# A change to a kernel

A Trainium2 kernel in Tile. Each change is traced through the code before it is run; then its result is given, and at the end why.

## The inputs

From the reference program:

~~~python
D_MODEL = 1024
BATCH = 1
SEQ = 256
DEPTH = 1
GRID_W = 64
CTX_LEN = 256
N_HEADS = 8
HEAD_DIM = 64
ATT_W = N_HEADS * HEAD_DIM
WIN_H = 8
WIN_W = 16
POOL_WINDOWS = (2, 4, 8, 16)
POOL_GROUPS = 4
POOL_DIM = 128
POOL_W = POOL_GROUPS * POOL_DIM
PROJ_W = 3 * ATT_W + POOL_W + 2 * D_MODEL
SPLIT_POINTS = (ATT_W, 2 * ATT_W, 3 * ATT_W, 3 * ATT_W + POOL_W, 3 * ATT_W + POOL_W + D_MODEL)
N_GROUPS = 4
EXPERTS_PER_GROUP = 8
N_EXPERTS = N_GROUPS * EXPERTS_PER_GROUP
TOP_K_EXPERT = 2
D_EXPERT = 512
N_MOD = 6
DEEPNORM_ALPHA = (2.0 * DEPTH) ** 0.25
DEEPNORM_BETA = (8.0 * DEPTH) ** -0.25
LN_EPS = 1e-5
NEG_INF = -1e30
kernel_name = "hybrid_natten_pool_hmoe_dit"
~~~

The reference program's inputs, by name, type and shape:

~~~text
x: float32 [1, 256, 1024]
c: float32 [1, 1024]
ctx: float32 [1, 256, 1024]
c_ctx: float32 [1024]
ln_in_g: float32 [1024]
ln_in_b: float32 [1024]
w_mod: float32 [1, 1024, 6144]
b_mod: float32 [1, 6144]
w_in: float32 [1, 1024, 4096]
rpb: float32 [1, 8, 15, 31]
w_pool_grp: float32 [1, 4, 128, 128]
pool_scale: float32 [1, 512]
w_attn_proj: float32 [1, 512, 1024]
w_pool_proj: float32 [1, 512, 1024]
w_out: float32 [1, 1024, 1024]
ln1_g: float32 [1, 1024]
ln1_b: float32 [1, 1024]
w_router_group: float32 [1, 1024, 4]
b_router_group: float32 [1, 4]
w_router_expert: float32 [1, 1024, 32]
b_router_expert: float32 [1, 32]
w_expert_gate: float32 [1, 32, 1024, 512]
w_expert_up: float32 [1, 32, 1024, 512]
w_expert_down: float32 [1, 32, 512, 1024]
ln2_g: float32 [1, 1024]
ln2_b: float32 [1, 1024]
~~~

## The kernel

This version passes the check below. Parts that the changes do not touch are left out, as marked.

~~~python
from contextlib import ExitStack
import concourse.bass as bass
import concourse.tile as tile
from concourse import mybir
from concourse.bass import ds
from concourse._compat import with_exitstack
F32 = mybir.dt.float32
F32R = mybir.dt.float32r
BF = mybir.dt.bfloat16
I32 = mybir.dt.int32
AF = mybir.ActivationFunctionType
OP = mybir.AluOpType
AX = mybir.AxisListType
PSUM = bass.MemoryType.PSUM
D = 1024
KD = 8
T = 256
H = 8
NE = 32
FE = 512
CAP = 64
OV = 25
EG = 2
ALPHA = 2.0 ** 0.25
EPS = 1e-5
NEG = -1e30
WINS = (2, 4, 8, 16)
PIECES = ((0, 256, 512, 768, 1024), (0, 256, 512, 768, 1024))
@with_exitstack
def block_kernel(ctx, tc, x, cx, cols, rows, gate_bias, bands, w_mod, w_in, bias, w_grp, w_attn, w_pool, w_out,
                 w_rg, w_re, b_r, w_gate, w_up, w_down, out):
    nc = tc.nc
    P = 128
    keep = ctx.enter_context(tc.tile_pool(name="keep", bufs=1))
    longs = ExitStack()
    N = longs.enter_context(tc.tile_pool(name="N", bufs=1))
    ring = ctx.enter_context(tc.tile_pool(name="ring", bufs=8, side="right"))
    ps = ctx.enter_context(tc.tile_pool(name="ps", bufs=1, space=PSUM))
    V = nc.vector
    def acc(name):
        return ps.tile([P, 512], F32, tag="acc", bufs=4, name=name)
    def two(name):
        return ps.tile([P, 512], F32, tag="two", bufs=2, name=name)
    def tmpb(name):
        return ps.tile([P, 512], F32, tag="tmp", bufs=2, name=name)
    def big(shape, name):
        return ring.tile(shape, F32, tag="big", name=name)
    early = [True]
    def fx(ins):
        return tc.keep_in_program_order(ins) if early[0] else ins
    def split(hi, lo, src, low=None):
        fx(nc.scalar.copy(hi, src))
        fx((low or V).tensor_sub(lo, src, hi.bitcast(F32)))
    def mm3(o, ws, i0, ms, j0, start, stop):
        for n, (a, b) in enumerate(((0, 0), (0, 1), (1, 0))):
            nc.tensor.matmul(o, lhsT=ws[a][i0], rhs=ms[b][j0], start=start and n == 0, stop=stop and n == 2,
                             skip_group_check=True)
    def flat(t):
        return t.rearrange("p a b -> p (a b)")
    ALL = slice(None)
    colt = keep.tile([P, 84], F32, name="colt")
    nc.sync.dma_start(colt, cols)
    G_IN, B_IN, B_SH, B_SC, C_LAT, C_CTX, L1G, L1B, B_SH2, B_SC2, P_SC = range(0, 88, 8)
    ident = keep.tile([P, P], F32, name="ident")
    nc.gpsimd.memset(ident, 1.0)
    nc.gpsimd.affine_select(ident, ident, pattern=[[1, P]], compare_op=OP.is_equal, fill=0.0, base=0,
                            channel_multiplier=-1)
    epst = keep.tile([P, 1], F32, name="epst")
    nc.gpsimd.memset(epst, EPS)
    selc = N.tile([P, 2], F32, name="selc")
    nc.gpsimd.tensor_add(selc, ident[:, 0:2], ident[:, 32:34])
    nc.gpsimd.tensor_add(selc, selc, ident[:, 64:66])
    nc.gpsimd.tensor_add(selc, selc, ident[:, 96:98])
    ones = N.tile([P, P], F32, name="ones")
    nc.gpsimd.memset(ones, 1.0)
    onesb = N.tile([P, P], BF, name="onesb")
    nc.gpsimd.memset(onesb, 1.0)
    before = N.tile([P, P], BF, name="before")
    nc.gpsimd.affine_select(before, onesb, pattern=[[1, P]], compare_op=OP.is_gt, fill=0.0, base=0,
                            channel_multiplier=-1)
    iota = keep.tile([P, CAP], F32, name="iota")
    nc.gpsimd.iota(iota, pattern=[[1, CAP]], base=1, channel_multiplier=0, allow_small_or_imprecise_dtypes=True)
    zeros = N.tile([P, 256], F32, name="zeros")
    nc.gpsimd.memset(zeros, 0.0)
    rev = N.tile([P, NE], F32, name="rev")
    nc.gpsimd.iota(rev, pattern=[[-1, NE]], base=NE, channel_multiplier=0, allow_small_or_imprecise_dtypes=True)
    hrow = [N.tile([P, D], F32, name=f"hrow{i}") for i in range(2)]
    g2b = keep.tile([P, D], F32, name="g2b")
    sil = N.tile([P, KD, 32], F32, name="sil")
    kv = keep.tile([P, 8, 512], F32, tag="k16", name="kv")
    kT, vr = kv[:, 0:4, :], kv[:, 4:8, :]
    xbs = ExitStack()
    XB = xbs.enter_context(tc.tile_pool(name="XB", bufs=2))
    wss = ExitStack()
    W = wss.enter_context(tc.tile_pool(name="W", bufs=4))
    xas = ExitStack()
    XA = xas.enter_context(tc.tile_pool(name="XA", bufs=2))
    gts = ExitStack()
    G = gts.enter_context(tc.tile_pool(name="G", bufs=1))
    atts = ExitStack()
    Q = atts.enter_context(tc.tile_pool(name="Q", bufs=1))
    S1 = atts.enter_context(tc.tile_pool(name="S1", bufs=2))
    ctxs = ExitStack()
    C = ctxs.enter_context(tc.tile_pool(name="C", bufs=2))
    def x4(X, name, dt=F32):
        return X.tile([P, D], dt, tag="x4", bufs=2, name=name)
    def moments(src, name):
        st = keep.tile([P, 2, 6], F32, tag="st", bufs=2, name=name + "st")
        for i in range(2):
            V.bn_stats(st[:, i, :], src[i])
        mv = keep.tile([P, 4], F32, tag="mv", bufs=4, name=name + "mv")
        V.bn_aggr(mv[:, 0:2], flat(st))
        nc.scalar.activation(mv[:, 2:3], mv[:, 1:2], AF.Sqrt, bias=epst, scale=1.0)
        V.reciprocal(mv[:, 3:4], mv[:, 2:3])
        return mv
    def halves(t):
        return [t[:, 512 * j:512 * j + 512] for j in range(2)]
    V.memset(sil, 0.0)
    for j, c0 in enumerate((C_LAT, C_CTX)):
        with tc.high_priority():
            nc.scalar.activation(sil[:, :, j], colt[:, c0:c0 + 8], AF.Silu)
    mu4 = N.tile([P, 4], F32, name="mu4")
    with tc.high_priority():
        nc.scalar.activation(mu4[:, 0:1], epst, AF.Sqrt)
    w_in_k = w_in.rearrange("(k p) f -> p k f", p=P)
    w_mod_k = w_mod.rearrange("(k p) f -> p k f", p=P)
    wqs, wms = {}, {}
    def load_mod(k):
        wms[k] = big([P, KD, 2, P], f"wm{k}")
        for s in range(2):
            nc.sync.dma_start(wms[k][:, :, s, :], w_mod_k[:, :, D * s + P * k:D * s + P * k + P])
    def load_qk(k):
        if k % 2 == 0:
            wqs[k] = wqs[k + 1] = big([P, 2, D], f"wq{k}")
        nc.sync.dma_start(wqs[k][:, k % 2, :], w_in_k[:, k, 0:D])
    xn = []
    def load_x(i):
        t = x4((XA, XB)[i // 2], f"xn{i}")
        nc.sync.dma_start(t, (x if i < 2 else cx)[P * (i % 2):P * (i % 2) + P, :])
        xn.append(t)
    load_mod(0)
    for i in range(4):
        load_x(i)
    load_qk(0)
    def spread(i):
        st = keep.tile([P, 2, 6], F32, tag="st", bufs=2, name=f"x{i}st")
        for j, t in enumerate(halves(xn[i])):
            fx(V.bn_stats(st[:, j, :], t))
        mv = keep.tile([P, 4], F32, tag="mv", bufs=4, name=f"x{i}mv")
        fx(V.bn_aggr(mv[:, 0:2], flat(st)))
        fx(nc.scalar.activation(mv[:, 2:3], mv[:, 1:2], AF.Sqrt, bias=epst, scale=1.0))
        return mv
    def normalise(i, mv):
        fx(V.reciprocal(mv[:, 3:4], mv[:, 2:3]))
        if i % 2:
            fx(V.tensor_scalar(xn[i], xn[i], mv[:, 0:1], mv[:, 3:4], op0=OP.subtract, op1=OP.mult))
        else:
            fx(V.scalar_tensor_tensor(mv[:, 2:3], mv[:, 0:1], -1.0, mv[:, 3:4], op0=OP.mult, op1=OP.mult))
            fx(nc.scalar.activation(xn[i], xn[i], AF.Identity, bias=mv[:, 2:3], scale=mv[:, 3:4]))
    def wsplit(src, name, low=None):
        hi = W.tile([P, 512], F32R, tag="whi", name=name + "h")
        lo = W.tile([P, 512], F32R, tag="wlo", name=name + "l")
        split(hi, lo, src, low)
        return hi, lo
    hL = G.tile([P, 2, KD, 256], F32R, name="hL")
    hC = C.tile([P, 2, KD, 256], F32R, bufs=1, name="hC")
# ... lines 167 to 169 left out
    bst = Q.tile([P, H, 6, 64], F32, name="bst")
    qT = Q.tile([P, 4, 256], F32, name="qT")
    def modulation(k):
# ... lines 173 to 181 left out
        pms = C.tile([P, 2, P], F32, tag="pms", name=f"pms{k}")
        fx(V.tensor_copy(flat(pms), pm[:, 0:256]))
        return pm, pms
    def modulation_columns(k, pm, pms):
        for s in range(2):
            tc.keep_in_program_order(nc.tensor.matmul(pm[:, 256 + 2 * s:258 + 2 * s], lhsT=pms[:, s, :], rhs=selc, start=True, stop=True))
        mc = C.tile([P, 2, 2], F32, tag="mc", name=f"mc{k}")
        fx(V.tensor_scalar(mc[:, 0], pm[:, 256:258], colt[:, B_SH + k:B_SH + k + 1], None, op0=OP.add))
        fx(V.tensor_scalar(mc[:, 1], pm[:, 258:260], colt[:, B_SC + k:B_SC + k + 1], 1.0, op0=OP.add, op1=OP.add))
        sc = C.tile([P, 2, 2], F32, tag="sc", name=f"sc{k}")
        fx(V.scalar_tensor_tensor(sc[:, 0], mc[:, 1], colt[:, B_IN + k:B_IN + k + 1], mc[:, 0], op0=OP.mult,
                               op1=OP.add))
        fx(V.tensor_scalar(sc[:, 1], mc[:, 1], colt[:, G_IN + k:G_IN + k + 1], None, op0=OP.mult))
        return sc
    def turn_x(k, js):
        pt = tmpb(f"pt{k}{js[0]}")
        for i in range(2 * js[0], 2 * js[-1] + 2):
            nc.tensor.transpose(pt[:, P * i:P * i + P], xn[i][:, P * k:P * k + P], ident)
        return pt
    def modulate(k, sc, js, pt=None):
        pt = pt or turn_x(k, js)
        hm = C.tile([P, 512], F32, tag="hm", name=f"hm{k}{js[0]}")
        for j in js:
            hs = slice(256 * j, 256 * j + 256)
            fx(V.tensor_scalar(hm[:, hs], pt[:, hs], sc[:, 1, j:j + 1], sc[:, 0, j:j + 1], op0=OP.mult, op1=OP.add))
            split(hTs[j][0][:, k, :], hTs[j][1][:, k, :], hm[:, hs])
    def queries(k):
        ws = first.pop(0) if first else wsplit(wqs[k][:, k % 2, 0:512], f"wqs{k}")
        for m in range(4):
            mm3(qa[m // 2][:, 256 * (m % 2):256 * (m % 2) + 256], ws, (ALL, slice(P * m, P * m + P)),
                hTs[0], (ALL, k), k == 0 and m % 2 == 0, k == 7)
    def keys(k):
        ws = first.pop(0) if first else wsplit(wqs[k][:, k % 2, 512:1024], f"wks{k}")
        for m in range(4):
            for j in range(2):
                mm3(ka[m][:, 256 * j:256 * j + 256], ws, (ALL, slice(P * m, P * m + P)), hTs[j], (ALL, k),
                    k == 0 and j == 0, k == 7)
# ... lines 219 to 254 left out
    gin, bin_ = (N.tile([P, D], F32, tag=f"bc{i}", name=f"gb{i}") for i in range(2))
# ... lines 256 to 260 left out
    G2c = keep.tile([P, KD], F32, name="G2c")
    B2c = keep.tile([P, KD], F32, name="B2c")
    shc = N.tile([P, KD], F32, name="shc")
    scc = N.tile([P, KD], F32, name="scc")
    gbias = N.tile([P, 2, 256], F32, name="gbias")
# ... lines 266 to 268 left out
    def mod_sum(n, E=V):
# ... lines 270 to 272 left out
        if ms is None:
            ms = N.tile([P, 256], F32, tag="ms", bufs=2, name=f"ms{n}")
# ... lines 275 to 301 left out
        def cc(base):
            return colt[:, base + 2 * (n % 4):base + 2 * (n % 4) + 2]
# ... lines 304 to 310 left out
    def scores(n):
# ... lines 312 to 315 left out
        sb = S1.tile([P, 512], F32, tag="sb", bufs=4, name=f"sb{n}")
        mx = S1.tile([P, 8], F32, tag="mx", bufs=6, name=f"mx{n}")
# ... lines 318 to 325 left out
    def turn_p(n):
        sb = sbs.pop(n)
        pt = tmpb(f"ptt{n}")
        for j in range(4):
            nc.tensor.transpose(pt[:, P * j:P * j + P], sb[:, P * j:P * j + P], ident)
        t = S.tile([P, 4, P], F32, tag="pT", bufs=4, name=f"pT{n}")
        nc.scalar.copy(flat(t), pt)
        pTs[n] = t
# ... lines 334 to 336 left out
    g1b = N.tile([P, D], F32, tag="bc0", name="g1b")
# ... lines 338 to 353 left out
    S = scrs.enter_context(tc.tile_pool(name="S", bufs=2))
# ... lines 355 to 378 left out
    B = gts.enter_context(tc.tile_pool(name="B", bufs=1))
    ring2 = ctx.enter_context(tc.tile_pool(name="ring2", bufs=4, side="right"))
    wpa = keep.tile([P, 4, D], F32, tag="k16", name="wpa")
    band = big([P, 4, 2, 256], "band")
    nc.sync.dma_start(band, bands)
    ur = B.tile([P, 2, 512], F32, name="ur")
# ... lines 385 to 397 left out
    wgt = B.tile([P, 4, P], F32, name="wgt")
    nc.sync.dma_start(wgt, w_grp.rearrange("g i o -> i g o"))
    ypT = [x4(XB, f"ypT{i}", F32R).rearrange("p (k t) -> p k t", k=4) for i in range(2)]
    for g in range(4):
# ... lines 402 to 405 left out
        pd = B.tile([P, 256], F32, tag="pd", bufs=2, name=f"pd{g}")
# ... lines 407 to 409 left out
        py = B.tile([P, 256], F32, tag="pd", bufs=2, name=f"py{g}")
        nc.scalar.activation(py, pq[:, 0:256], AF.Copy, scale=colt[:, P_SC + g:P_SC + g + 1])
        split(ypT[0][:, g, :], ypT[1][:, g, :], py)
    sg = [ring2.tile([P, KD, 256], F32, tag="big2", name=f"sg{b}") for b in range(2)]
# ... lines 414 to 430 left out
    ring3 = ctx.enter_context(tc.tile_pool(name="ring3", bufs=3, side="right"))
    for b, w in enumerate((w_attn, w_pool)):
# ... lines 433 to 447 left out
        if b == 0:
            xas.close()
            ring5 = ctx.enter_context(tc.tile_pool(name="ring5", bufs=1, side="right"))
        if b == 1:
            mT = keep.tile([P, 2, KD, 256], F32R, tag="k16", name="mT")
# ... lines 453 to 473 left out
    rw = N.tile([P, D], F32, tag="bc1", name="rw")
# ... lines 475 to 481 left out
    gb = N.tile([P, 72], F32, name="gb")
    for i, t in enumerate((GW, BW)):
        V.tensor_reduce(gb[:, 36 * i:36 * i + 36], t.rearrange("p k e -> p e k"), axis=AX.X, op=OP.add)
    brow = N.tile([1, 36], F32, name="brow")
# ... lines 486 to 489 left out
    gbs = N.tile([P, 72], F32, name="gbs")
# ... lines 491 to 495 left out
    rst = [N.tile([P, 2, 6], F32, name=f"rst{i}") for i in range(2)]
    def logits(j, i):
        for k in range(4):
            nc.tensor.matmul(pls[i][:, 0:36], lhsT=rT[j][:, k, P * i:P * i + P], rhs=GW[:, 4 * j + k, :],
                             start=j == 0 and k == 0, stop=j == 1 and k == 3)
    for j in range(2):
        cs = slice(512 * j, 512 * j + 512)
        oa = [acc(f"oa{i}{j}") for i in range(2)]
        todo = []
        for k in range(KD):
# ... lines 506 to 516 left out
            else:
                todo.append((k, ws))
        for i in range(2):
            ts = slice(P * i, P * i + P)
            for k, ws in todo:
                mm3(oa[i], mT2, (ALL, k, ts), ws, (ALL, ALL), False, k == 7)
            h = hrow[i][:, cs]
            V.scalar_tensor_tensor(h, h, ALPHA, oa[i], op0=OP.mult, op1=OP.add)
            V.bn_stats(rst[i][:, j, :], h)
            pt = tmpb(f"pth{i}{j}")
            hv = h.rearrange("p (a q b) -> p a b q", a=2, b=2)
            for k in range(4):
                nc.tensor.transpose(pt[:, P * k:P * k + P], hv[:, k // 2, k % 2, :], ident)
            nc.scalar.copy(rT[j][:, :, ts], pt.rearrange("p (a b) -> p a b", a=4))
        if j == 0:
            for i in range(2):
                logits(0, i)
    wss.close()
    ring4 = ctx.enter_context(tc.tile_pool(name="ring4", bufs=2, side="right"))
# ... lines 536 to 539 left out
    ring6 = ctx.enter_context(tc.tile_pool(name="ring6", bufs=1, side="right"))
    lg = N.tile([P, 2, 36], F32, name="lg")
    hx = keep.tile([P, 2, 2, KD, P], F32R, tag="k16", name="hx")
    for i in range(2):
        mv = N.tile([P, 5], F32, name=f"rmv{i}")
        V.bn_aggr(mv[:, 0:2], flat(rst[i]))
        nc.scalar.activation(mv[:, 2:3], mv[:, 1:2], AF.Sqrt, bias=epst, scale=1.0)
        V.reciprocal(mv[:, 3:4], mv[:, 2:3])
        V.tensor_scalar(mv[:, 4:5], mv[:, 3:4], -1.0, None, op0=OP.mult)
        mvs.append(mv)
    for i in range(2):
        V.scalar_tensor_tensor(lg[:, i, :], gbs[:, 0:36], mvs[i][:, 0:1], pls[i][:, 0:36], op0=OP.mult, op1=OP.subtract)
        V.scalar_tensor_tensor(lg[:, i, :], lg[:, i, :], mvs[i][:, 4:5], gbs[:, 36:72], op0=OP.mult, op1=OP.add)
    for i in range(2):
        hv = [hx[:, a, i].rearrange("p (a b) q -> p a b q", a=4) for a in range(2)]
        z = N.tile([P, D], F32, tag=f"bc{i}", name=f"z{i}")
# ... lines 556 to 558 left out
        zv = z.rearrange("p (a q b) -> p a b q", a=4, b=2)
        n = 4 if i == 0 else 2
        nc.gpsimd.tensor_sub(hv[1][:, 0:n], zv[:, 0:n], hv[0][:, 0:n].bitcast(F32))
        if n < 4:
            rest = (hv[1][:, n:4], zv[:, n:4], hv[0][:, n:4].bitcast(F32))
    def rt(shape, name):
        return N.tile(shape, F32, name=name)
    def kt(shape, name):
        return keep.tile(shape, F32, name=name)
    def bc(a, n):
        return a.unsqueeze(2).to_broadcast([P, 2, n])
    def ttr(o, a, b, op, m):
        V.tensor_tensor_reduce(o, a, b, 1.0, -3.0e38, op, OP.max, m)
    g2 = []
    for j in range(2):
        pb = acc(f"pg{j}")
        for n, ms in sums[2 * j:2 * j + 2]:
            tc.keep_in_program_order(nc.tensor.matmul(pb[:, 256 * (n % 2):256 * (n % 2) + 256], lhsT=ones, rhs=ms, start=True, stop=True))
        g2.append(pb)
    warm = two("warm")
    for _ in range(3):
        tc.keep_in_program_order(nc.tensor.matmul(warm[0:36], lhsT=lg[:, 1, :], rhs=hrow[1][:, 0:512], start=True, stop=True))
    gm = rt([P, 2], "gm")
    V.tensor_reduce(gm, lg[:, :, 0:4], axis=AX.X, op=OP.max)
    g4 = rt([P, 2, 4], "g4")
    gx = rt([P, 2], "gx")
# ... lines 585 to 589 left out
    se = [rt([P, 2, NE], f"se{j}") for j in range(2)]
    mm = rt([P, 2, 2], "mm")
    for i in range(2):
        ttr(se[0][:, i].rearrange("p (g e) -> p g e", g=4), lg[:, i, 4:36].rearrange("p (g e) -> p g e", g=4),
            g4[:, i, :].unsqueeze(2).to_broadcast([P, 4, 8]), OP.add, mm[:, i, 0:1])
    eq = [rt([P, 2, NE], f"eq{j}") for j in range(2)]
    oh = [kt([P, 2, NE], f"oh{j}") for j in range(2)]
    ox = rt([P, 2, 2], "ox")
    asg = N.tile([P, 2, NE], BF, name="asg")
    for j in range(2):
        V.tensor_tensor(eq[j], se[j], bc(mm[:, :, j], NE), op=OP.is_equal)
        for i in range(2):
            ttr(eq[j][:, i], eq[j][:, i], rev, OP.mult, ox[:, i, j:j + 1])
        for i in range(2):
            if j == 0:
                V.tensor_scalar(oh[0][:, i], eq[0][:, i], ox[:, i, 0:1], -3.0e38, op0=OP.is_equal, op1=OP.mult)
            else:
                V.scalar_tensor_tensor(asg[:, i], eq[1][:, i], ox[:, i, 1:2], oh[0][:, i], op0=OP.is_equal,
                                       op1=OP.add)
        if j == 0:
            for i in range(2):
                ttr(se[1][:, i], se[0][:, i], oh[0][:, i], OP.add, mm[:, i, 1:2])
            for i in range(2):
                V.tensor_scalar(oh[0][:, i], eq[0][:, i], ox[:, i, 0:1], None, op0=OP.is_equal)
    for i in range(2):
        V.tensor_scalar(oh[1][:, i], eq[1][:, i], ox[:, i, 1:2], None, op0=OP.is_equal)
    E = nc.gpsimd
# ... lines 617 to 622 left out
    ee = kt([P, 2], "ee")
    E.tensor_sub(ee, mm[:, :, 1], mm[:, :, 0])
    nc.scalar.activation(ee, ee, AF.Exp)
    for j in range(2):
        nc.scalar.copy(g2b[:, 512 * j:512 * j + 512], g2[j])
    dn = kt([P, 2], "dn")
    E.tensor_mul(dn, ee, gs[:, :, 0])
# ... lines 630 to 633 left out
    comb = keep.tile([P, 2, NE], F32, name="comb")
    E.tensor_mul(comb, oh[0], bc(pw[:, :, 0], NE))
    E.tensor_mul(oh[1], oh[1], bc(pw[:, :, 1], NE))
    E.tensor_add(comb, comb, oh[1])
    pos = keep.tile([P, 2, NE], F32, name="pos")
    for i in range(2):
        pl = tmpb(f"pc_{i}")
        if i == 1:
            nc.tensor.matmul(pl[:, 0:NE], lhsT=onesb, rhs=asg[:, 0, :], start=True, stop=False)
        nc.tensor.matmul(pl[:, 0:NE], lhsT=before, rhs=asg[:, i, :], start=i == 0, stop=True)
        V.scalar_tensor_tensor(pos[:, i, :], pl[:, 0:NE], 1.0, asg[:, i, :], op0=OP.add, op1=OP.mult)
    pl = tmpb("pcnt")
    for i in range(2):
        nc.tensor.matmul(pl[:, 0:NE], lhsT=onesb, rhs=asg[:, i, :], start=i == 0, stop=i == 1)
    cnt = keep.tile([P, 1], I32, name="cnt")
    V.tensor_reduce(cnt, pl[:, 0:NE], axis=AX.X, op=OP.max)
    longs.close()
    M = ctx.enter_context(tc.tile_pool(name="M", bufs=2))
    ring7 = ctx.enter_context(tc.tile_pool(name="ring7", bufs=1, side="right"))
    pinned = [False]
    def pin(ins):
        return tc.keep_in_program_order(ins) if pinned[0] else ins
    def mm(*a, **k):
        return pin(nc.tensor.matmul(*a, **k))
    def tr(*a):
        return pin(nc.tensor.transpose(*a))
    def dispatch(n, posv, combv, io, tag):
        w = n * CAP
        OH = keep.tile([P, 2, EG * CAP], F32R, tag="OH", name="OH" + tag)[:, :, 0:w]
        OG = M.tile([P, 2, w], F32, tag="OG", name="OG" + tag)
        for i in range(2):
            o = OH[:, i, :].rearrange("p (e s) -> p e s", e=n)
            V.tensor_tensor(o, io.unsqueeze(1).to_broadcast([P, n, CAP]),
                            posv[:, i, :].unsqueeze(2).to_broadcast([P, n, CAP]), op=OP.is_equal)
        if tag == "d0":
            tc.keep_in_program_order(V.tensor_sub(*rest))
        xg = M.tile([P, KD, w], F32, tag="xg", name="xg" + tag)
        def step(k2):
            pd = tmpb("pd" + tag + str(k2))
            for kk in range(2):
                k = 2 * k2 + kk
                for a in range(4):
                    mm(pd[:, w * kk:w * kk + w], lhsT=hx[:, a % 2, a // 2, k, :],
                                     rhs=OH[:, a // 2, :], start=a == 0, stop=a == 3)
            for kk in range(2):
                k = 2 * k2 + kk
                src = pd[:, w * kk:w * kk + w]
                if kk:
                    nc.scalar.activation(xg[:, k, :], src, AF.Identity, bias=B2c[:, k:k + 1], scale=G2c[:, k:k + 1])
                else:
                    V.tensor_scalar(xg[:, k, :], src, G2c[:, k:k + 1], B2c[:, k:k + 1], op0=OP.mult, op1=OP.add)
            for i in range(2 if k2 == 3 else 0):
                o = OH[:, i, :].rearrange("p (e s) -> p e s", e=n)
                ins = V.tensor_tensor(OG[:, i, :].rearrange("p (e s) -> p e s", e=n), o.bitcast(F32),
                                      combv[:, i, :].unsqueeze(2).to_broadcast([P, n, CAP]), op=OP.mult)
                if tag == "d0":
                    tc.keep_in_program_order(ins)
        return xg, OG, step
    def gate_up(xg, c0, wgu, tag, mid=None):
        gu = two("gu" + tag).rearrange("p (a b) -> p a b", a=2)
        for k in range(KD):
            if mid:
                mid(k)
            w = wgu(k)
            for f in range(2):
                mm(gu[64 * f:64 * f + 64], lhsT=xg[:, k, c0:c0 + CAP],
                                 rhs=w[:, :, 256 * f:256 * f + 256], start=k == 0, stop=k == 7)
        si = M.tile([P, 256], F32, tag="si", bufs=1, name="si" + tag)
        nc.scalar.activation(si, gu[:, 0, :], AF.Silu)
        V.tensor_mul(si, gu[:, 1, :], si)
        return si
    def turn(si, tag):
        pt = tmpb("pat" + tag)
        for m in range(2):
            tr(pt[:, P * m:P * m + P], si[:, P * m:P * m + P], ident)
        aT = M.tile([P, 2, 2, CAP], F32, tag="aT", bufs=2, name="aT" + tag)
        nc.scalar.copy(aT.rearrange("p a b c -> p (a b c)"), pt[:, 0:256])
        return aT
    def down(aT, wd, ypt, par, tag):
        y = tmpb("y" + tag)
        for f in range(4):
            w = wd(f)
            for d in range(2):
                mm(y[64 * d:64 * d + 64], lhsT=aT[:, f % 2, f // 2, :],
                                 rhs=w[:, 512 * d:512 * d + 512], start=f == 0, stop=f == 3)
        yp = ypt()
        for d in range(2):
            V.tensor_mul(yp[64 * par:64 * par + 64, 512 * d:512 * d + 512], y[64 * d:64 * d + 64],
                         g2b[64 * d:64 * d + 64, 512 * d:512 * d + 512])
        return yp
    def spread_back(OG, c0, n, tag):
        po = tmpb("pot" + tag)
        for i in range(2):
            tr(po[0:n, P * i:P * i + P], OG[:, i, c0:c0 + n], ident)
        OT = M.tile([P, 256], F32, tag="OT", bufs=1, name="OT" + tag)
        V.tensor_copy(OT[0:n], po[0:n, 0:256])
        return OT
    r1, r2, r3, r4 = (ring, "big"), (ring2, "big2"), (ring3, "big3"), (ring4, "big4")
    order = [r2] * 2 + [r3] * 3 + [r1] * 4 + [r2] * 2 + [r1] * 4 + [r4] * 2 + [(ring6, "big6"), (ring7, "big7")]
    order.insert(5, (ring5, "big5"))
    slot = [0]
    def wtile(shape, name):
        r, t = order[slot[0] % 20]
        slot[0] += 1
        return r.tile(shape, F32, tag=t, name=name)
    def load_gate_up(e):
        ts = []
        for q in range(4):
            t = wtile([P, 2, 2, 512], f"wgu{e}_{q}")
            for s, w in enumerate((w_gate, w_up)):
                nc.sync.dma_start(t[:, s], w[e].rearrange("(a p b) f -> a p b f", a=4, b=2)[q])
            ts.append(t)
        return lambda k: ts[k // 2][:, :, k % 2, :]
    def load_down(e):
        ts = []
        for q in range(2):
            t = wtile([P, 2, D], f"wd{e}_{q}")
            wk = w_down[e].rearrange("(k p) f -> p k f", p=P)
            nc.sync.dma_start(t, wk[:, 2 * q:2 * q + 2, :])
            ts.append(t)
        return lambda f: ts[f // 2][:, f % 2, :]
    ya = [[acc(f"ya{i}{d}") for d in range(2)] for i in range(2)]
    def group(e0, n):
        es = slice(e0, e0 + n)
        return dispatch(n, pos[:, :, es], comb[:, :, es], iota, f"d{e0}")
    def overflow():
        with tc.For_i(0, NE, 1) as ev:
            pe = M.tile([P, 2, 2], F32, tag="pe", bufs=1, name="pe")
            V.tensor_copy(pe[:, 0, :].unsqueeze(2), pos[:, :, ds(ev, 1)])
            V.tensor_copy(pe[:, 1, :].unsqueeze(2), comb[:, :, ds(ev, 1)])
            def wgu(k):
                t = M.tile([P, 2, 512], F32, tag="yp", bufs=1, name=f"owg{k}")
                for s, w in enumerate((w_gate, w_up)):
                    nc.gpsimd.dma_start(t[:, s:s + 1, :],
                                      w[ds(ev, 1)].rearrange("o (a p b) f -> p (o a) b f", a=4, b=2)[:, k // 2, k % 2:k % 2 + 1, :])
                return t
            def wd(f):
                t = M.tile([P, 1, D], F32, tag="yp", bufs=1, name=f"owd{f}")
                nc.gpsimd.dma_start(t, w_down[ds(ev, 1)].rearrange("o (k p) f -> p (o k) f", p=P)[:, f:f + 1, :])
                return t[:, 0, :]
            for b in range(1, T // CAP):
                io = M.tile([P, CAP], F32, tag="io", bufs=1, name=f"io{b}")
                V.tensor_scalar(io, iota, float(CAP * b), None, op0=OP.add)
                xg, OG, step = dispatch(1, pe[:, 0, :].unsqueeze(2), pe[:, 1, :].unsqueeze(2), io, f"o{b}")
                si = gate_up(xg, 0, wgu, f"o{b}", lambda k: k % 2 or step(k // 2))
                yp = down(turn(si, f"o{b}"), wd, lambda: M.tile([P, D], F32, tag="yp", bufs=1, name=f"ypo{b}"), 0, f"o{b}")
                OT = spread_back(OG, 0, CAP, f"o{b}")
                for i in range(2):
                    for d in range(2):
                        cs = slice(512 * d, 512 * d + 512)
                        po = tmpb(f"po{b}{i}{d}")
                        mm(po, lhsT=OT[0:CAP, P * i:P * i + P], rhs=yp[0:CAP, cs], start=True,
                                         stop=True)
                        V.tensor_add(res[:, i, cs], res[:, i, cs], po)
    def two_rows(i, name):
        r, t = wtile([P, 2, D], name + "r"), wtile([P, 2, D], name)
        nc.sync.dma_start(r[0:1], rows[:, D * i:D * i + 2 * D])
        for j in range(2):
            for d in range(2):
                c = slice(512 * d, 512 * d + 512)
                nc.gpsimd.partition_broadcast(t[:, j, c], r[0:1, j, c])
        return t
    def first_residual():
        r = wtile([P, 2, D], "res")
        l1 = two_rows(2, "l1")
        for i in range(2):
            o = r[:, i]
            a, b = (hx[:, j, i].rearrange("p (a b) q -> p a b q", a=4).bitcast(F32) for j in range(2))
            V.tensor_add(o.rearrange("p (a q b) -> p a b q", a=4, b=2), a, b)
            V.scalar_tensor_tensor(o, o, ALPHA, l1[:, 0], op0=OP.mult, op1=OP.mult)
            V.scalar_tensor_tensor(o, l1[:, 1], ALPHA, o, op0=OP.mult, op1=OP.add)
        return r
    parts = sorted(((i, a, b) for i in range(2) for a, b in zip(PIECES[i], PIECES[i][1:])),
                   key=lambda t: (t[1] // 256 + t[0] * 1.5, t[1]))
    loaded, groups, acts, outs = {}, {}, {}, {}
    def last_two(e):
        for i in range(2):
            loaded[e + i] = (load_gate_up(e + i), {})
        for i, a, b in parts:
            wds = loaded[e + i][1]
            if a % 512 == 0:
                wds[a // 512] = wtile([P, 4, 512], f"wd{e + i}_{a // 512}")
            nc.sync.dma_start(wds[a // 512][:, :, a % 512:a % 512 + b - a],
                              w_down[e + i].rearrange("(k p) f -> p k f", p=P)[:, :, a:b])
    def load_ahead(e):
        if e < NE - 2:
            loaded[e] = (load_gate_up(e), load_down(e))
        elif e == NE - 2:
            last_two(e)
    def start_pair(e):
        if e % 2 == 0:
            OG = groups[e // 2][1]
            outs[e // 2] = (spread_back(OG, 0, 2 * CAP, f"e{e}"), M.tile([P, D], F32, tag="yp", bufs=1, name=f"yp{e}"))
    def finish(e):
        down(acts[e], loaded[e][1], lambda: outs[e // 2][1], e % 2, f"e{e}")
    def gather_pair(e, ids=((0, 0), (0, 1), (1, 0), (1, 1))):
        OT, yp = outs[e // 2]
        for i, d in ids:
            mm(ya[i][d], lhsT=OT[:, P * i:P * i + P], rhs=yp[:, 512 * d:512 * d + 512], start=e < 2,
               stop=e >= NE - 2)
    load_ahead(0)
    load_ahead(1)
    groups[0] = group(0, EG)
    acts_in = {}
    PIN = 28
    def prepare(g):
        if g not in groups and 2 * g < NE:
            groups[g] = group(EG * g, EG)
            return list(range(4))
        return []
    def old_work(e):
        acts[e] = turn(acts_in.pop(e), f"e{e}")
        start_pair(e)
        finish(e)
        if e % 2:
            gather_pair(e)
    for e in range(NE):
        if e == OV - 1:
            res = first_residual()
        load_ahead(e + 2)
        if e == NE - 4:
            l2 = two_rows(4, "l2")
        last = e >= NE - 2
        pinned[0] = e < 2 or e >= PIN
        todo = prepare(e // 2 + 1) if e % 2 and e >= PIN else []
        g = e // 2
        def mid(k):
            if e == 0 and k % 2 == 0:
                for k2 in ((0, 1), (2,), (3,), ())[k // 2]:
                    groups[0][2](k2)
            if e < PIN or e == PIN:
                if e - 1 in acts_in and k == (2 if e == 1 else 1):
                    acts[e - 1] = turn(acts_in.pop(e - 1), f"e{e - 1}")
                    mine.append(e - 1)
                if mine and k == (3 if e == 1 else 2):
                    start_pair(e - 1)
                    finish(e - 1)
                    if e % 2 == 0:
                        gather_pair(e - 1)
                    mine.clear()
            if todo and k in (2, 4):
                groups[g + 1][2](todo.pop(0))
            if e == NE - 1 and k == 2:
                acts[e - 1] = turn(acts_in.pop(e - 1), f"e{e - 1}")
                start_pair(e - 1)
        mine = []
        if e % 2 == 0 and e:
            for k2 in prepare(g):
                groups[g][2](k2)
        si = gate_up(groups[g][0], CAP * (e % 2), loaded[e][0], f"e{e}", mid)
        acts_in[e] = si
        if e < PIN:
            if e == OV:
                old_work(e)
            if e % 2 == 1 and e != OV and e + 1 < NE:
                for k2 in prepare(g + 1):
                    groups[g + 1][2](k2)
        elif e == NE - 2:
            if PIN < e:
                gather_pair(e - 1)
        elif e == NE - 1:
            acts_in[e] = si
        else:
            late = e % 2 == 0 and e != PIN and e != OV + 1
            if late:
                gather_pair(e - 1, ((0, 0), (0, 1), (1, 0)))
            if todo:
                groups[g + 1][2](todo.pop(0))
            acts[e] = turn(acts_in.pop(e), f"e{e}")
            start_pair(e)
            if late:
                gather_pair(e - 1, ((1, 1),))
            if todo:
                groups[g + 1][2](todo.pop(0))
            finish(e)
            if e == OV:
                gather_pair(e)
        if e == OV:
            most = nc.values_load(cnt[0:1, 0:1], min_val=0, max_val=T)
            with tc.If(most > CAP):
                was, pinned[0] = pinned[0], False
                overflow()
                pinned[0] = was
        if e == OV + 1:
            for i in range(2):
                for d in range(2):
                    mm(ya[i][d], lhsT=ident, rhs=res[:, i, 512 * d:512 * d + 512], start=False,
                                     stop=False)
    OT, yp = outs[NE // 2 - 1]
    fx = tc.keep_in_program_order
    stats = [M.tile([P, 2, 6], F32, name=f"fst{i}", bufs=1) for i in range(2)]
    def piece(n, e, c, w):
        y = (two, tmpb)[n // 2 % 2](f"yl{n}")
        wd = loaded[NE - 2 + e][1][c // 512]
        for f in range(4):
            for d in range(2):
                o = c % 512 + w * d
                mm(y[64 * d:64 * d + 64, 0:w], lhsT=acts[NE - 2 + e][:, f % 2, f // 2, :], rhs=wd[:, f, o:o + w],
                   start=f == 0, stop=f == 3)
        for d in range(2):
            o = slice(c + w * d, c + w * d + w)
            fx(V.tensor_mul(yp[64 * e:64 * e + 64, o], y[64 * d:64 * d + 64, 0:w], g2b[64 * d:64 * d + 64, o]))
    def gather(c0, c1):
        for i in range(2):
            t = ya[i][c0 // 512]
            mm(t[:, c0 % 512:c0 % 512 + c1 - c0], lhsT=OT[:, P * i:P * i + P], rhs=yp[:, c0:c1], start=False,
               stop=c1 % 512 == 0)
            if c1 % 512 == 0:
                fx(V.bn_stats(stats[i][:, c0 // 512, :], t))
    ready = []
    for n, (i, a, b) in enumerate(parts):
        piece(n, i, a, (b - a) // 2)
        if n == 0:
            acts[NE - 1] = turn(acts_in.pop(NE - 1), f"e{NE - 1}")
        while ready:
            gather(*ready.pop(0))
        if i:
            ready.append((a, b))
    gather(*ready.pop(0))
    l2g, l2b = l2[:, 0], l2[:, 1]
    fin = keep.tile([P, 2, D], F32, tag="k16", name="fin")
    mvs = []
    for i in range(2):
        mv = M.tile([P, 5], F32, name=f"fmv{i}", bufs=1)
        fx(V.bn_aggr(mv[:, 0:2], flat(stats[i])))
        nc.scalar.activation(mv[:, 2:3], mv[:, 1:2], AF.Sqrt, bias=epst, scale=1.0)
        mvs.append(mv)
    def first(i, d):
        cs = slice(512 * d, 512 * d + 512)
        fx(V.scalar_tensor_tensor(fin[:, i, cs], ya[i][d], mvs[i][:, 0:1], l2g[:, cs], op0=OP.subtract, op1=OP.mult))
    def second(i, d):
        cs = slice(512 * d, 512 * d + 512)
        f = fin[:, i, cs]
        if i == 0:
            fx(nc.scalar.activation(f, f, AF.Copy, scale=mvs[i][:, 3:4]))
            fx(nc.gpsimd.tensor_add(f, f, l2b[:, cs]))
        else:
            fx(V.scalar_tensor_tensor(f, f, mvs[i][:, 3:4], l2b[:, cs], op0=OP.mult, op1=OP.add))
    def write(i, d):
        cs = slice(512 * d, 512 * d + 512)
        fx(nc.sync.dma_start(out[P * i:P * i + P, cs], fin[:, i, cs]))
    for i in range(2):
        for d in range(2):
            first(i, d)
            if d == 0:
                fx(V.reciprocal(mvs[i][:, 3:4], mvs[i][:, 2:3]))
            if i == 0:
                second(i, d)
# ... lines 982 to 986 left out
def kernel(**inputs):
# ... lines 988 to 991 left out
    def col(v):
        return np.asarray(v).reshape(-1, 128).T
    def pair(v):
        return np.asarray(v).reshape(4, 128, 2).transpose(1, 0, 2).reshape(128, 8)
# ... lines 996 to 999 left out
    arrays["cols"] = np.concatenate(
        [col(a["ln_in_g"]), col(a["ln_in_b"]), col(b_mod[0:1024]), col(b_mod[1024:2048]), col(a["c"][0]),
         col(a["c_ctx"]), pair(a["ln1_g"][0]), pair(a["ln1_b"][0]), pair(b_mod[3072:4096]), pair(b_mod[4096:5120]),
         col(a["pool_scale"][0])], axis=1)
    arrays["rows"] = np.concatenate(
        [a["ln_in_g"], a["ln_in_b"], a["ln1_g"][0], a["ln1_b"][0], a["ln2_g"][0], a["ln2_b"][0]])[None]
    arrays["gate_bias"] = np.stack([b_mod[2048:3072].reshape(4, 256), b_mod[5120:6144].reshape(4, 256)], axis=1)
    s, t = np.arange(256)[:, None], np.arange(256)[None, :]
    bands = []
    for w in WINS:
        lo, hi = np.maximum(t - w // 2, 0), np.minimum(t + w // 2, 256)
        bands.append(((s >= lo) & (s < hi)) / np.float32(hi - lo) - (s == t))
    arrays["bands"] = np.stack(bands).astype(np.float32).reshape(4, 2, 128, 256).transpose(2, 0, 1, 3)
    arrays["w_mod"] = a["w_mod"][0]
# ... lines 1014 to 1023 left out
    for n in ("w_expert_gate", "w_expert_up", "w_expert_down"):
        arrays[n] = a[n][0]
    nc = bacc.Bacc("TRN2", target_bir_lowering=False, num_devices=1)
    feed, args = {}, []
    for n, v in arrays.items():
        v = np.ascontiguousarray(v)
        feed[f"in_{n}_dram"] = v
        args.append(nc.dram_tensor(f"in_{n}_dram", v.shape, mybir.dt.from_np(v.dtype), kind="ExternalInput").ap())
    args.append(nc.dram_tensor("out_0_dram", (T, D), F32, kind="ExternalOutput").ap())
    with tile.TileContext(nc) as tc:
        block_kernel(tc, *args)
    r = run(nc, [feed], core_ids=[0])
    return r.results[0]["out_0_dram"].reshape(1, T, D)
~~~

## The check

Each version is built for the chip and then run in the instruction-level simulator with its race detector on. The run must end, and the outputs must be finite and agree with the reference within bounds. A version can fail by a data race, a semaphore race, a deadlock, NaN or inf, wrong values, a read of memory that it has not written, or a refusal by the build. The simulator fills memory that was never written with NaN and refuses most reads of bytes that still belong to an earlier tile. Tile gives a tile its slot at its first write; tiles of one tag take their slots in the order in which the code first writes them, while other ready work may be reordered; a deadlock over slots is found when the kernel is built. The race detector takes semaphore waits and drains, with what follows from them, as order. Queue order serves between TensorE's matmuls and transposes, except in the row-tile case below; on another engine it does not order a compute instruction's write after an earlier compute instruction's read, whatever the distance. It also counts as data races, when nothing orders them, two engines on one PSUM bank and 32-partition quadrant, reads included; two matmuls from different row tiles of one tiling mode into one bank and quadrant; and two Pool instructions in which different Q7 cores both read or both write the same 16 partitions, the cores being counted from each operand's start partition. A wait on an engine's compute instruction covers its earlier compute instructions. Most reads of SBUF or PSUM bytes last written under another tensor's name are refused, padding included.

## Change 1, to the kernel above

~~~diff
--- before.py
+++ after.py
@@ -18,9 +18,9 @@
 H = 8
 NE = 32
 FE = 512
-CAP = 64
-OV = 25
-EG = 2
+CAP = 32
+EG = 4
+OV = 23
 ALPHA = 2.0 ** 0.25
 EPS = 1e-5
 NEG = -1e30
@@ -645,8 +645,9 @@
     pl = tmpb("pcnt")
     for i in range(2):
         nc.tensor.matmul(pl[:, 0:NE], lhsT=onesb, rhs=asg[:, i, :], start=i == 0, stop=i == 1)
-    cnt = keep.tile([P, 1], I32, name="cnt")
-    V.tensor_reduce(cnt, pl[:, 0:NE], axis=AX.X, op=OP.max)
+    cnt = keep.tile([P, NE + 1], I32, name="cnt")
+    V.tensor_reduce(cnt[:, NE:NE + 1], pl[:, 0:NE], axis=AX.X, op=OP.max)
+    V.tensor_copy(cnt[:, 0:NE], pl[:, 0:NE])
     longs.close()
     M = ctx.enter_context(tc.tile_pool(name="M", bufs=2))
     ring7 = ctx.enter_context(tc.tile_pool(name="ring7", bufs=1, side="right"))
@@ -690,36 +691,35 @@
                     tc.keep_in_program_order(ins)
         return xg, OG, step
     def gate_up(xg, c0, wgu, tag, mid=None):
-        gu = two("gu" + tag).rearrange("p (a b) -> p a b", a=2)
+        gu = two("gu" + tag)[:, 0:256].rearrange("p (a b) -> p a b", a=2)
         for k in range(KD):
             if mid:
                 mid(k)
             w = wgu(k)
-            for f in range(2):
-                mm(gu[64 * f:64 * f + 64], lhsT=xg[:, k, c0:c0 + CAP],
-                                 rhs=w[:, :, 256 * f:256 * f + 256], start=k == 0, stop=k == 7)
-        si = M.tile([P, 256], F32, tag="si", bufs=1, name="si" + tag)
+            for f in range(4):
+                mm(gu[32 * f:32 * f + 32], lhsT=xg[:, k, c0:c0 + CAP],
+                   rhs=w[:, :, P * f:P * f + P], start=k == 0, stop=k == 7)
+        si = M.tile([P, P], F32, tag="si", bufs=2, name="si" + tag)
         nc.scalar.activation(si, gu[:, 0, :], AF.Silu)
         V.tensor_mul(si, gu[:, 1, :], si)
         return si
     def turn(si, tag):
         pt = tmpb("pat" + tag)
-        for m in range(2):
-            tr(pt[:, P * m:P * m + P], si[:, P * m:P * m + P], ident)
-        aT = M.tile([P, 2, 2, CAP], F32, tag="aT", bufs=2, name="aT" + tag)
-        nc.scalar.copy(aT.rearrange("p a b c -> p (a b c)"), pt[:, 0:256])
+        tr(pt[:, 0:P], si, ident)
+        aT = M.tile([P, 4, CAP], F32, tag="aT", bufs=2, name="aT" + tag)
+        nc.scalar.copy(flat(aT), pt[:, 0:P])
         return aT
     def down(aT, wd, ypt, par, tag):
         y = tmpb("y" + tag)
         for f in range(4):
             w = wd(f)
-            for d in range(2):
-                mm(y[64 * d:64 * d + 64], lhsT=aT[:, f % 2, f // 2, :],
-                                 rhs=w[:, 512 * d:512 * d + 512], start=f == 0, stop=f == 3)
+            for d in range(4):
+                mm(y[32 * d:32 * d + 32, 0:256], lhsT=aT[:, f, :], rhs=w[:, 256 * d:256 * d + 256],
+                   start=f == 0, stop=f == 3)
         yp = ypt()
-        for d in range(2):
-            V.tensor_mul(yp[64 * par:64 * par + 64, 512 * d:512 * d + 512], y[64 * d:64 * d + 64],
-                         g2b[64 * d:64 * d + 64, 512 * d:512 * d + 512])
+        for d in range(4):
+            V.tensor_mul(yp[32 * par:32 * par + 32, 256 * d:256 * d + 256], y[32 * d:32 * d + 32, 0:256],
+                         g2b[32 * d:32 * d + 32, 256 * d:256 * d + 256])
         return yp
     def spread_back(OG, c0, n, tag):
         po = tmpb("pot" + tag)
@@ -758,9 +758,7 @@
         return dispatch(n, pos[:, :, es], comb[:, :, es], iota, f"d{e0}")
     def overflow():
         with tc.For_i(0, NE, 1) as ev:
-            pe = M.tile([P, 2, 2], F32, tag="pe", bufs=1, name="pe")
-            V.tensor_copy(pe[:, 0, :].unsqueeze(2), pos[:, :, ds(ev, 1)])
-            V.tensor_copy(pe[:, 1, :].unsqueeze(2), comb[:, :, ds(ev, 1)])
+            mine = nc.values_load(cnt[0:1, ds(ev, 1)], min_val=0, max_val=T)
             def wgu(k):
                 t = M.tile([P, 2, 512], F32, tag="yp", bufs=1, name=f"owg{k}")
                 for s, w in enumerate((w_gate, w_up)):
@@ -771,7 +769,7 @@
                 t = M.tile([P, 1, D], F32, tag="yp", bufs=1, name=f"owd{f}")
                 nc.gpsimd.dma_start(t, w_down[ds(ev, 1)].rearrange("o (k p) f -> p (o k) f", p=P)[:, f:f + 1, :])
                 return t[:, 0, :]
-            for b in range(1, T // CAP):
+            def block(b):
                 io = M.tile([P, CAP], F32, tag="io", bufs=1, name=f"io{b}")
                 V.tensor_scalar(io, iota, float(CAP * b), None, op0=OP.add)
                 xg, OG, step = dispatch(1, pe[:, 0, :].unsqueeze(2), pe[:, 1, :].unsqueeze(2), io, f"o{b}")
@@ -785,6 +783,14 @@
                         mm(po, lhsT=OT[0:CAP, P * i:P * i + P], rhs=yp[0:CAP, cs], start=True,
                                          stop=True)
                         V.tensor_add(res[:, i, cs], res[:, i, cs], po)
+            with tc.If(mine > CAP):
+                pe = M.tile([P, 2, 2], F32, tag="pe", bufs=1, name="pe")
+                V.tensor_copy(pe[:, 0, :].unsqueeze(2), pos[:, :, ds(ev, 1)])
+                V.tensor_copy(pe[:, 1, :].unsqueeze(2), comb[:, :, ds(ev, 1)])
+                block(1)
+                for b in range(2, T // CAP):
+                    with tc.If(mine > CAP * b):
+                        block(b)
     def two_rows(i, name):
         r, t = wtile([P, 2, D], name + "r"), wtile([P, 2, D], name)
         nc.sync.dma_start(r[0:1], rows[:, D * i:D * i + 2 * D])
@@ -820,33 +826,27 @@
             loaded[e] = (load_gate_up(e), load_down(e))
         elif e == NE - 2:
             last_two(e)
-    def start_pair(e):
-        if e % 2 == 0:
-            OG = groups[e // 2][1]
-            outs[e // 2] = (spread_back(OG, 0, 2 * CAP, f"e{e}"), M.tile([P, D], F32, tag="yp", bufs=1, name=f"yp{e}"))
-    def finish(e):
-        down(acts[e], loaded[e][1], lambda: outs[e // 2][1], e % 2, f"e{e}")
-    def gather_pair(e, ids=((0, 0), (0, 1), (1, 0), (1, 1))):
-        OT, yp = outs[e // 2]
-        for i, d in ids:
-            mm(ya[i][d], lhsT=OT[:, P * i:P * i + P], rhs=yp[:, 512 * d:512 * d + 512], start=e < 2,
-               stop=e >= NE - 2)
+    def open_group(g):
+        outs[g] = (spread_back(groups[g][1], 0, P, f"g{g}"), M.tile([P, D], F32, tag="yp", bufs=1, name=f"yp{g}"))
+    def close_group(g):
+        OT, yp = outs[g]
+        for i in range(2):
+            for d in range(2):
+                mm(ya[i][d], lhsT=OT[:, P * i:P * i + P], rhs=yp[:, 512 * d:512 * d + 512], start=g == 0, stop=False)
+    def prepare(g):
+        groups[g] = group(EG * g, EG)
+        return groups[g][2]
     load_ahead(0)
     load_ahead(1)
-    groups[0] = group(0, EG)
+    step = prepare(0)
     acts_in = {}
-    PIN = 28
-    def prepare(g):
-        if g not in groups and 2 * g < NE:
-            groups[g] = group(EG * g, EG)
-            return list(range(4))
-        return []
     def old_work(e):
         acts[e] = turn(acts_in.pop(e), f"e{e}")
-        start_pair(e)
-        finish(e)
-        if e % 2:
-            gather_pair(e)
+        if e % EG == 0:
+            open_group(e // EG)
+        down(acts[e], loaded[e][1], lambda: outs[e // EG][1], e % EG, f"e{e}")
+        if e % EG == EG - 1:
+            close_group(e // EG)
     for e in range(NE):
         if e == OV - 1:
             res = first_residual()
@@ -854,62 +854,23 @@
         if e == NE - 4:
             l2 = two_rows(4, "l2")
         last = e >= NE - 2
-        pinned[0] = e < 2 or e >= PIN
-        todo = prepare(e // 2 + 1) if e % 2 and e >= PIN else []
-        g = e // 2
+        pinned[0] = e < 1 or last
+        g, j = e // EG, e % EG
         def mid(k):
             if e == 0 and k % 2 == 0:
-                for k2 in ((0, 1), (2,), (3,), ())[k // 2]:
-                    groups[0][2](k2)
-            if e < PIN or e == PIN:
-                if e - 1 in acts_in and k == (2 if e == 1 else 1):
-                    acts[e - 1] = turn(acts_in.pop(e - 1), f"e{e - 1}")
-                    mine.append(e - 1)
-                if mine and k == (3 if e == 1 else 2):
-                    start_pair(e - 1)
-                    finish(e - 1)
-                    if e % 2 == 0:
-                        gather_pair(e - 1)
-                    mine.clear()
-            if todo and k in (2, 4):
-                groups[g + 1][2](todo.pop(0))
+                step(k // 2)
+            if e - 1 in acts_in and e - 1 < NE - 2 and k == 2:
+                old_work(e - 1)
             if e == NE - 1 and k == 2:
                 acts[e - 1] = turn(acts_in.pop(e - 1), f"e{e - 1}")
-                start_pair(e - 1)
-        mine = []
-        if e % 2 == 0 and e:
-            for k2 in prepare(g):
-                groups[g][2](k2)
-        si = gate_up(groups[g][0], CAP * (e % 2), loaded[e][0], f"e{e}", mid)
-        acts_in[e] = si
-        if e < PIN:
-            if e == OV:
-                old_work(e)
-            if e % 2 == 1 and e != OV and e + 1 < NE:
-                for k2 in prepare(g + 1):
-                    groups[g + 1][2](k2)
-        elif e == NE - 2:
-            if PIN < e:
-                gather_pair(e - 1)
-        elif e == NE - 1:
-            acts_in[e] = si
-        else:
-            late = e % 2 == 0 and e != PIN and e != OV + 1
-            if late:
-                gather_pair(e - 1, ((0, 0), (0, 1), (1, 0)))
-            if todo:
-                groups[g + 1][2](todo.pop(0))
-            acts[e] = turn(acts_in.pop(e), f"e{e}")
-            start_pair(e)
-            if late:
-                gather_pair(e - 1, ((1, 1),))
-            if todo:
-                groups[g + 1][2](todo.pop(0))
-            finish(e)
-            if e == OV:
-                gather_pair(e)
+        acts_in[e] = gate_up(groups[g][0], CAP * j, loaded[e][0], f"e{e}", mid)
+        if j == EG - 2 and e < NE - EG:
+            step = prepare(g + 1)
+            for k2 in range(4):
+                step(k2)
         if e == OV:
-            most = nc.values_load(cnt[0:1, 0:1], min_val=0, max_val=T)
+            old_work(e)
+            most = nc.values_load(cnt[0:1, NE:NE + 1], min_val=0, max_val=T)
             with tc.If(most > CAP):
                 was, pinned[0] = pinned[0], False
                 overflow()
@@ -919,20 +880,21 @@
                 for d in range(2):
                     mm(ya[i][d], lhsT=ident, rhs=res[:, i, 512 * d:512 * d + 512], start=False,
                                      stop=False)
-    OT, yp = outs[NE // 2 - 1]
+    OT, yp = outs[NE // EG - 1]
     fx = tc.keep_in_program_order
     stats = [M.tile([P, 2, 6], F32, name=f"fst{i}", bufs=1) for i in range(2)]
     def piece(n, e, c, w):
         y = (two, tmpb)[n // 2 % 2](f"yl{n}")
         wd = loaded[NE - 2 + e][1][c // 512]
         for f in range(4):
-            for d in range(2):
+            for d in range(4):
                 o = c % 512 + w * d
-                mm(y[64 * d:64 * d + 64, 0:w], lhsT=acts[NE - 2 + e][:, f % 2, f // 2, :], rhs=wd[:, f, o:o + w],
+                mm(y[32 * d:32 * d + 32, 0:w], lhsT=acts[NE - 2 + e][:, f, :], rhs=wd[:, f, o:o + w],
                    start=f == 0, stop=f == 3)
-        for d in range(2):
+        p = 64 + 32 * e
+        for d in range(4):
             o = slice(c + w * d, c + w * d + w)
-            fx(V.tensor_mul(yp[64 * e:64 * e + 64, o], y[64 * d:64 * d + 64, 0:w], g2b[64 * d:64 * d + 64, o]))
+            fx(V.tensor_mul(yp[p:p + 32, o], y[32 * d:32 * d + 32, 0:w], g2b[32 * d:32 * d + 32, o]))
     def gather(c0, c1):
         for i in range(2):
             t = ya[i][c0 // 512]
@@ -942,7 +904,7 @@
                 fx(V.bn_stats(stats[i][:, c0 // 512, :], t))
     ready = []
     for n, (i, a, b) in enumerate(parts):
-        piece(n, i, a, (b - a) // 2)
+        piece(n, i, a, (b - a) // 4)
         if n == 0:
             acts[NE - 1] = turn(acts_in.pop(NE - 1), f"e{NE - 1}")
         while ready:
~~~

### Trace

1. Hunks in order.
 - Constants: CAP 64→32, EG 2→4, OV 25→23.
 - `cnt` becomes [P, 33] I32, with a copy of counts.
 - `gate_up`: four column tiles of 32 rows, `gu` in columns 0:256 of a "two" bank, `si` [P,128] bufs 2.
 - `turn`: one transpose, `aT` [P,4,32].
 - `down`: four 32-row tiles of 256 columns in a "tmp" bank.
 - `overflow`: `mine` loaded per expert, nested `tc.If`, `block(b)`.
 - Helpers become `open_group`, `close_group`, `prepare`; the main loop is simpler.
 - Tail: `OT, yp = outs[NE // EG - 1]`, `piece` with quarters at partition 64+32e, width (b-a)//4.

2. Constants. `EG * CAP` is still 128, so OH, OG and xg keep their group shapes, and pd still uses 256 columns of its bank. `iota` shrinks from 256 to 128 bytes. `cnt` grows from 4 to 132 bytes; in 32-byte units that is 32→160, so keep's total does not move. In M, si and aT do not grow in sum and io shrinks. Space closes.

3. `cnt`. `V.tensor_copy(cnt[:, 0:NE], pl[:, 0:NE])` reads fp32 PSUM and writes int32 SBUF on VectorE, which may read PSUM. Column 32 gets the maximum. All 33 columns are written before `values_load`, and `onesb` makes every row equal.

4. `gate_up`. For f=0..3, output `gu[32f:32f+32]` is [32,2,128], the moving operand `w[:, :, P*f:P*f+P]` is [128,2,128], and the stationary operand has 32 columns. Does `start` at f=1 wipe f=0? The Trainium skill's PSUM page says the zero region is the bank times the quadrants written; each f has its own quadrant. Start partitions 0/32/64/96 are the column tiles its TensorE page names. All contract over 128 rows, so no two row tiles meet. Row 32f+s, column c of si is slot s, feature 128f+c, and all 128 rows are written before Silu. ACT reads half 0, then V reads half 1 of the same bank, but V also needs si from ACT, so they are ordered.

5. `turn` and `down`. The transpose puts (c, 32f+s) in pt[:, 0:128]; `flat(aT)` gives aT[c,f,s]. `wd(f)` holds rows 128f+c of w_down, matching `aT[:, f, :]`. y[32d.., 0:256] is output columns 256d..256d+255. `V.tensor_mul` has one PSUM and one SBUF input, both starting at 32d, and writes yp at 32*par. g2b's rows are all equal (a ones matmul), so using row 32d is right. Values close.

6. Expert 0. Pinned, with `step(0..3)` at k=0,2,4,6. step(k2) writes xg[:, 2k2] and xg[:, 2k2+1], just ahead of the matmuls at those k. Group 0's OG is written in step(3), and `open_group(0)` comes at e=1, k=2, in `old_work(0)`. No read precedes its write.

7. First trips of the loop: e=1 k=2 runs old_work(0), opening group 0 and writing yp[0:32]. e=2: old_work(1); then j==2, so prepare(1) and its four steps. e=3: old_work(2). e=4: group 1's xg is read while old_work(3) writes yp[96:128] and `close_group(0)` starts all four ya banks. At e=5, old_work(4) takes OT and yp, both bufs=1, after the close. With two xg slots, group 2 at e=6 needs group 0's, last read at e=3. OH has one slot, and its readers finish within the steps. aT: at most two live. No cycle appears.

8. Middle trip, OV=23. res is built at e=22; at the end of e=22 prepare(6) also runs. At e=23, mid does old_work(22), gate_up(23) follows, then `old_work(e)` does 23, and 23%4==3 closes group 5. So yp, OT, aT and si are free before the If. Can overflow's xg and OG, two slots each, get one while group 6 holds one? Group 5's xg was last read in gate_up(23) and its OG at open, so one slot of each is free; successive blocks pass it on after release. The slot comes from a free pool, so group 6's need not be waited for.

9. Overflow. `mine = nc.values_load(cnt[0:1, ds(ev, 1)], ...)` reads written bytes, index 0..31. `pe` is assigned in `overflow` before `block(1)` reads it through its closure. Block b covers positions 32b+1..32b+32, needed exactly when the count exceeds 32b; b=1 is under `mine > CAP`, b=2..7 under their own tests. Could a skipped block leave a later read unwritten? Every tile of a block, `wgu` and `wd` tiles included, is written and read inside the block, and pe is written in the outer If. The final matmul uses OT[0:32] and yp[0:32], both fully written, one row tile at partition 0. Additions to res are in place on a written tile.

10. Ring slots. All wtiles are 2048 floats. Experts 0..23 use indices 0..143; res is 144, l1's two are 145 and 146, expert 24 is 147..152, expert 26 is 159..164. Index 164 reuses 144's place, and res is last read at e=24. At e=28 the loads are wgu30/31 at 183..190, wd at 191..194, l2 at 195 and 196. The last needs the slot of 176, expert 28's down tile, which old_work(28) finishes at e=29, or that of 177, expert 29's first gate and up tile. The pinned matmuls of e=30 wait on nothing later than themselves.

11. Tail. old_work(28) at e=29 opens group 7; old_work(29) at e=30 fills yp[32:64]. At e=31 the guard `e - 1 < NE - 2` is 30<30, false, so only turn(30) runs. `piece` writes p=64 for expert 30 and p=96 for 31, with w=64: four quarters span a piece of 256 columns, and o stays within the 512-wide wd tile. `gather` runs only after i=1's piece, so all 128 rows of yp are written for those columns. `close_group(7)` is never called, so nothing is counted twice. `stop` comes at c1%512==0.

12. Residual. At e=24, after gate_up, the ident matmul adds res with start False onto ya opened at e=4. Every ya tile has its own bank, so no other group's start clears it.

13. Left-out lines are not judged; no printed change alters a name they need.

14. No fault stands. The riskiest new access is overflow's use of xg and OG while group 6 holds one slot of each; group 5's last readers, `gate_up` and the `old_work(e)` before the If, close it. Next comes the register-indexed `values_load` inside the loop with nested Ifs, whose operand is written before `longs.close()`. The forecast is a pass, with some doubt left on the builder's handling of nested conditionals.

Verdict before the run: it passes the check (chance of passing: 76 in 100).

### Result

The version deadlocked.

~~~text
DeadlockException: Deadlock detected!
Tile xgo1_5341 (needed by I-5304, BassTileConditionalBlock from kernel.py::874) is waiting for a slot of tag 'xg' of pool 'M' (bufs=2); only 1 of that tag's slots is held (by xgd24_5137), but this control-flow block can't start until as many are free as its body uses.
Tile wd26_1_6503 (needed by I-6504, InstDMACopy from kernel.py::752) is waiting for a slot of tag 'big3' of pool 'ring3' (bufs=3); all of that tag's slots are held by res_5042, wd26_0_6501, wgu26_3_6498.
Tile wgu27_2_6551 (needed by I-6552, InstDMACopy from kernel.py::744) is waiting for a slot of tag 'big' of pool 'ring' (bufs=8); all of that tag's slots are held by wd24_1_5070, wgu24_0_5056, wgu24_1_5059, wgu24_2_5062, wgu25_0_5184, wgu25_1_5187, wgu25_2_5190, wgu27_1_6548.
Tile wd27_1_6559 (needed by I-6560, InstDMACopy from kernel.py::752) is waiting for a slot of tag 'big2' of pool 'ring2' (bufs=4); all of that tag's slots are held by wd24_0_5068, wgu24_3_5065, wgu26_1_6492, wgu26_2_6495.
Tile wd28_1_6642 (needed by I-6643, InstDMACopy from kernel.py::752) is waiting for a slot of tag 'big4' of pool 'ring4' (bufs=2); all of that tag's slots are held by wd25_0_5196, wgu25_3_5193.
Tile wgu29_1_6759 (needed by I-6760, InstDMACopy from kernel.py::744) is waiting for a slot of tag 'big6' of pool 'ring6' (bufs=1); all of that tag's slots are held by wd25_1_5198.
Tile wgu29_2_6762 (needed by I-6763, InstDMACopy from kernel.py::744) is waiting for a slot of tag 'big7' of pool 'ring7' (bufs=1); all of that tag's slots are held by wgu26_0_6489.
Tile wgu30_2_6839 (needed by I-6840, InstDMACopy from kernel.py::744) is waiting for a slot of tag 'big5' of pool 'ring5' (bufs=1); all of that tag's slots are held by wgu27_0_6545.
If the tiles on a line above must be live at the same time, raise bufs= for their tag or give some of them another tag.
  line 995, in kernel: with tile.TileContext(nc) as tc:
~~~

## Trying a fix

Line one of the message: `xgo1`, block 1's xg, finds one of the two xg slots held by `xgd24`, and the conditional block starts only when as many are free as its body uses. Its blocks b=1..7 call for xg more than twice, so likely both. `xgd24` is group 6, since e0 = 4*6. The new `if j == EG - 2 and e < NE - EG` prepares it at e=22, before the If of OV=23, and experts 24 to 27 read it after the If: a cycle. OG has the same shape: `open_group(6)` comes at e=25. The ring lines follow from stalled reads of res and experts 24 and later. Group 6 must be first written after the If. A third xg and OG slot would also serve but costs space; moving one prepare costs none.

~~~diff
--- before.py
+++ after.py
@@ -865,5 +865,5 @@
                 acts[e - 1] = turn(acts_in.pop(e - 1), f"e{e - 1}")
         acts_in[e] = gate_up(groups[g][0], CAP * j, loaded[e][0], f"e{e}", mid)
-        if j == EG - 2 and e < NE - EG:
+        if j == EG - 2 and e < NE - EG and e != OV - 1:
             step = prepare(g + 1)
             for k2 in range(4):
@@ -876,4 +876,7 @@
                 overflow()
                 pinned[0] = was
+            step = prepare(g + 1)
+            for k2 in range(4):
+                step(k2)
         if e == OV + 1:
             for i in range(2):
~~~

At the If, groups 0 to 5 are finished, so xg, OG, yp, OT, si and aT can all be released, and group 6 takes its slots afterwards, still before gate_up(24). No tile grows. Groups 1 to 5 and 7 keep their places. The remaining risk is a fault hidden behind the deadlock: the nested conditionals with their own slot counts, the register-indexed load of `mine`, or the pinned order of the tail. A pass is the likelier outcome. Chance of passing: 77 in 100.

The patched version passed the check.

The run confirms that moving group 6 behind the conditional closes the deadlock; the patched version was not run on a chip. The patch cures the fault for the check and gives up the overlap of group 6's dispatch with expert 23. "A third xg and OG slot would also serve" is unproven: seven blocks may claim all three. A separate tag for overflow's tiles is another place to mend, if M has the space; it was not tried.

## Why change 1 failed

Tile schedules an `If` as a discrete unit, so the slots that its body has still to take must be free when it is entered, whatever the body releases on the way.

The rule comes from the message. The earlier kernel kept to it with `e % 2 == 1 and e != OV`, which left the next `prepare` to e=26, after the conditional. The repair restores that order.

On a chip. The build stops while the instructions are being ordered, so no program exists and nothing reaches a chip.

The trace in hindsight. Step 8 went wrong. It saw that group 6 holds an `xg` and an `OG` slot across the conditional, then closed the question with "successive blocks pass it on after release. The slot comes from a free pool, so group 6's need not be waited for". That assumed slots inside the conditional are handed out one at a time, as in straight code.

The removed line `if e % 2 == 1 and e != OV and e + 1 < NE` was the printed clue: the passing kernel refused to dispatch ahead at expert `OV`, whose trip holds the conditional. The diff dropped the exception, and the new dispatch falls one trip earlier, at `OV - 1`. Step 1 called the main loop "simpler" without listing what that guard protected.

Step 7's "No cycle appears" covered only trips without the conditional. Step 14 named the right access as the riskiest and repeated the false closure. Steps 2 and 10 recount correctly.

To carry over. When a change prefetches a tile across a Tile conditional whose body uses the same tag, count as many of that tag's slots as the body has still to take as needed free at entry to the block, and look for a removed guard that kept the prefetch out.
